# Moving part of the activation-form sums of the attention phase from the vector engine to GpSimd

A Trainium2 kernel in raw Bass, reviewed for correctness before it was run.

## The reference

~~~python
import math
import jax, jax.numpy as jnp
from jax import lax
import numpy as np
D_MODEL = 1024
BATCH = 1
SEQ = 1024
DEPTH = 2
N_MIXERS = 2
N_A_LAYERS = (DEPTH + 1) // 2
N_B_LAYERS = DEPTH // 2
A_HEADS = 16
A_HEAD_DIM = 64
A_WIDTH = A_HEADS * A_HEAD_DIM
DILATION_PAIRS = ((128, 1), (512, 4), (2048, 16))
N_DIL = len(DILATION_PAIRS)
A_QBLOCK = 128
A_IN_COLS = N_DIL * 3 * A_WIDTH + A_WIDTH
SSM_INNER = 2 * D_MODEL
SSM_HEAD_DIM = 64
SSM_HEADS = SSM_INNER // SSM_HEAD_DIM
SSM_STATE = 128
SSM_GROUPS = 4
SSM_CONV = 5
SSM_CHUNK = 128
SSM_CONV_DIM = SSM_INNER + 2 * SSM_GROUPS * SSM_STATE
SSM_IN_COLS = SSM_INNER + SSM_CONV_DIM + 2 * SSM_HEADS
DEEPNORM_ALPHA = (2 * DEPTH) ** 0.25
DEEPNORM_BETA = (8 * DEPTH) ** -0.25
LN_EPS = 1e-5
RMS_EPS = 1e-5
kernel_name = "hybrid_dilated_attn_ssd_encoder"
def _layer_norm(x, g, b):
    xf = x.astype(jnp.float32)
    mu = jnp.mean(xf, axis=-1, keepdims=True)
    var = jnp.mean(jnp.square(xf - mu), axis=-1, keepdims=True)
    y = (xf - mu) * lax.rsqrt(var + LN_EPS) * g.astype(jnp.float32) + b.astype(jnp.float32)
    return y.astype(x.dtype)
def _rms_norm(x, g):
    xf = x.astype(jnp.float32)
    y = xf * lax.rsqrt(jnp.mean(jnp.square(xf), axis=-1, keepdims=True) + RMS_EPS)
    return (y * g.astype(jnp.float32)).astype(x.dtype)
def _alibi_slopes(n):
    return jnp.asarray(2.0 ** (-8.0 * (np.arange(n, dtype=np.float32) + 1.0) / n), dtype=jnp.float32)
def _dilated_group(q, k, v, window, dil, slopes):
    bsz, s, h, dh = q.shape
    length = s // dil
    radius = window // (2 * dil)
    qb = math.gcd(length, A_QBLOCK)
    nblk = length // qb
    span = qb + 2 * radius
    def to_sub(t):
        return t.reshape(bsz, length, dil, h, dh).transpose(0, 2, 3, 1, 4)
    qs = to_sub(q).reshape(bsz, dil, h, nblk, qb, dh)
    pad = ((0, 0), (0, 0), (0, 0), (radius, radius), (0, 0))
    kp = jnp.pad(to_sub(k), pad)
    vp = jnp.pad(to_sub(v), pad)
    idx = np.arange(nblk)[:, None] * qb + np.arange(span)[None, :]
    kb = kp[:, :, :, idx]
    vb = vp[:, :, :, idx]
    scores = jnp.einsum('bdhnqe,bdhnke->bdhnqk', qs, kb).astype(jnp.float32) / math.sqrt(dh)
    delta = np.arange(span)[None, :] - radius - np.arange(qb)[:, None]
    keypos = np.arange(nblk)[:, None, None] * qb + np.arange(span)[None, None, :] - radius
    valid = (np.abs(delta)[None] <= radius) & (keypos >= 0) & (keypos < length)
    dist = jnp.asarray(np.abs(delta) * dil, dtype=jnp.float32)
    alibi = -slopes[:, None, None] * dist[None]
    scores = jnp.where(valid, scores + alibi[None, None, :, None], -jnp.inf)
    m = jnp.max(scores, axis=-1, keepdims=True)
    p = jnp.exp(scores - m)
    z = jnp.sum(p, axis=-1, keepdims=True)
    o = jnp.einsum('bdhnqk,bdhnke->bdhnqe', p.astype(v.dtype), vb) / z.astype(v.dtype)
    lse = (m + jnp.log(z))[..., 0]
    o = o.reshape(bsz, dil, h, length, dh).transpose(0, 3, 1, 2, 4).reshape(bsz, s, h, dh)
    lse = lse.reshape(bsz, dil, h, length).transpose(0, 3, 1, 2).reshape(bsz, s, h)
    return o, lse
def _dilated_attention_mixer(h, w_in, w_out):
    bsz, s, _ = h.shape
    proj = h @ w_in
    qkv = proj[..., :N_DIL * 3 * A_WIDTH].reshape(bsz, s, N_DIL, 3, A_HEADS, A_HEAD_DIM)
    gate = proj[..., N_DIL * 3 * A_WIDTH:]
    slopes = _alibi_slopes(A_HEADS)
    outs, lses = [], []
    for g, (window, dil) in enumerate(DILATION_PAIRS):
        o, l = _dilated_group(qkv[:, :, g, 0], qkv[:, :, g, 1], qkv[:, :, g, 2], window, dil, slopes)
        outs.append(o)
        lses.append(l)
    wts = jax.nn.softmax(jnp.stack(lses, axis=-1), axis=-1).astype(h.dtype)
    o = jnp.einsum('bshg,bshgd->bshd', wts, jnp.stack(outs, axis=3))
    y = o.reshape(bsz, s, A_WIDTH) * jax.nn.silu(gate)
    return y @ w_out
def _segsum_exp(a_cum):
    t = a_cum.shape[-1]
    mask = np.tril(np.ones((t, t), dtype=bool))
    diff = a_cum[..., :, None] - a_cum[..., None, :]
    return jnp.where(mask, jnp.exp(jnp.where(mask, diff, 0.0)), 0.0)
def _ssd_scan(x, dt, a, bm, cm):
    bsz, s, h, p = x.shape
    g, n = bm.shape[-2:]
    rep = h // g
    nc = s // SSM_CHUNK
    xf = x.astype(jnp.float32)
    xg = (xf * dt[..., None]).reshape(bsz, nc, SSM_CHUNK, g, rep, p)
    bc = bm.astype(jnp.float32).reshape(bsz, nc, SSM_CHUNK, g, n)
    cc = cm.astype(jnp.float32).reshape(bsz, nc, SSM_CHUNK, g, n)
    ac = (dt * a).reshape(bsz, nc, SSM_CHUNK, h).transpose(0, 3, 1, 2)
    a_cum = jnp.cumsum(ac, axis=-1)
    lmat = _segsum_exp(a_cum).reshape(bsz, g, rep, nc, SSM_CHUNK, SSM_CHUNK)
    cb = jnp.einsum('bclgn,bcsgn->bgcls', cc, bc)
    y_diag = jnp.einsum('bgrcls,bcsgrp->bclgrp', cb[:, :, None] * lmat, xg)
    decay_states = jnp.exp(a_cum[..., -1:] - a_cum).reshape(bsz, g, rep, nc, SSM_CHUNK)
    states = jnp.einsum('bcsgn,bgrcs,bcsgrp->bcgrpn', bc, decay_states, xg)
    chunk_decay = jnp.moveaxis(jnp.exp(a_cum[..., -1]).reshape(bsz, g, rep, nc), 3, 0)
    def step(hstate, inp):
        dec, st = inp
        return hstate * dec[..., None, None] + st, hstate
    h0 = jnp.zeros((bsz, g, rep, p, n), jnp.float32)
    _, h_prev = lax.scan(step, h0, (chunk_decay, jnp.moveaxis(states, 1, 0)))
    h_prev = jnp.moveaxis(h_prev, 0, 1)
    out_decay = jnp.exp(a_cum).reshape(bsz, g, rep, nc, SSM_CHUNK)
    y_off = jnp.einsum('bclgn,bcgrpn,bgrcl->bclgrp', cc, h_prev, out_decay)
    return (y_diag + y_off).reshape(bsz, s, h, p)
def _ssd_mixer(h, w_in, conv_w, conv_b, dt_bias, a_log, d_skip, norm_w, w_out):
    bsz, s, _ = h.shape
    proj = h @ w_in
    z = proj[..., :SSM_INNER]
    xbc = proj[..., SSM_INNER:SSM_INNER + SSM_CONV_DIM]
    dt_raw = proj[..., SSM_INNER + SSM_CONV_DIM:].astype(jnp.float32)
    half = SSM_CONV // 2
    xbc = lax.conv_general_dilated(
        xbc, conv_w[:, None, :].astype(xbc.dtype), window_strides=(1,), padding=[(half, half)],
        dimension_numbers=('NWC', 'WIO', 'NWC'), feature_group_count=SSM_CONV_DIM)
    xbc = jax.nn.silu(xbc + conv_b)
    xs = xbc[..., :SSM_INNER].reshape(bsz, s, SSM_HEADS, SSM_HEAD_DIM)
    bm = xbc[..., SSM_INNER:SSM_INNER + SSM_GROUPS * SSM_STATE].reshape(bsz, s, SSM_GROUPS, SSM_STATE)
    cm = xbc[..., SSM_INNER + SSM_GROUPS * SSM_STATE:].reshape(bsz, s, SSM_GROUPS, SSM_STATE)
    dtb = dt_bias.astype(jnp.float32)
    dt_f = jax.nn.softplus(dt_raw[..., :SSM_HEADS] + dtb[0])
    dt_b = jax.nn.softplus(dt_raw[..., SSM_HEADS:] + dtb[1])
    a = -jnp.exp(a_log.astype(jnp.float32))
    y_f = _ssd_scan(xs, dt_f, a[0], bm, cm)
    flip = lambda t: jnp.flip(t, axis=1)
    y_b = flip(_ssd_scan(flip(xs), flip(dt_b), a[1], flip(bm), flip(cm)))
    y = y_f + y_b + d_skip.astype(jnp.float32)[:, None] * xs.astype(jnp.float32)
    y = y.astype(h.dtype).reshape(bsz, s, SSM_INNER) * jax.nn.silu(z)
    y = _rms_norm(y, norm_w)
    return y @ w_out
def setup_inputs(seed: int = 0) -> dict:
    key = jax.random.key(seed)
    ks = jax.random.split(key, 20)
    f32 = jnp.float32
    nrm = lambda k, shape, scale: jax.random.normal(k, shape, f32) * scale
    x = jax.random.normal(ks[0], (BATCH, SEQ, D_MODEL), f32)
    c = jax.random.normal(ks[1], (BATCH, D_MODEL), f32)
    ada_w = nrm(ks[2], (DEPTH, D_MODEL, 3 * D_MODEL), D_MODEL ** -0.5)
    ada_b = nrm(ks[3], (DEPTH, 3 * D_MODEL), 0.02)
    ln_g = 1.0 + nrm(ks[4], (DEPTH, D_MODEL), 0.02)
    ln_b = nrm(ks[5], (DEPTH, D_MODEL), 0.02)
    a_w_in = nrm(ks[6], (N_A_LAYERS, D_MODEL, A_IN_COLS), D_MODEL ** -0.5)
    a_w_out = nrm(ks[7], (N_A_LAYERS, A_WIDTH, D_MODEL), DEEPNORM_BETA * A_WIDTH ** -0.5)
    b_w_in = nrm(ks[8], (N_B_LAYERS, D_MODEL, SSM_IN_COLS), D_MODEL ** -0.5)
    b_conv_w = nrm(ks[9], (N_B_LAYERS, SSM_CONV, SSM_CONV_DIM), SSM_CONV ** -0.5)
    b_conv_b = nrm(ks[10], (N_B_LAYERS, SSM_CONV_DIM), 0.02)
    dt0 = jnp.exp(jax.random.uniform(ks[11], (N_B_LAYERS, 2, SSM_HEADS), f32,
                                     math.log(1e-3), math.log(1e-1)))
    b_dt_bias = dt0 + jnp.log(-jnp.expm1(-dt0))
    b_a_log = jnp.log(jax.random.uniform(ks[12], (N_B_LAYERS, 2, SSM_HEADS), f32, 1.0, 16.0))
    b_d = 1.0 + nrm(ks[13], (N_B_LAYERS, SSM_HEADS), 0.02)
    b_norm_w = 1.0 + nrm(ks[14], (N_B_LAYERS, SSM_INNER), 0.02)
    b_w_out = nrm(ks[15], (N_B_LAYERS, SSM_INNER, D_MODEL), DEEPNORM_BETA * SSM_INNER ** -0.5)
    return {"x": x, "c": c, "ada_w": ada_w, "ada_b": ada_b, "ln_g": ln_g, "ln_b": ln_b,
            "a_w_in": a_w_in, "a_w_out": a_w_out,
            "b_w_in": b_w_in, "b_conv_w": b_conv_w, "b_conv_b": b_conv_b,
            "b_dt_bias": b_dt_bias, "b_a_log": b_a_log, "b_d": b_d,
            "b_norm_w": b_norm_w, "b_w_out": b_w_out}
def reference(x, c, ada_w, ada_b, ln_g, ln_b, a_w_in, a_w_out,
              b_w_in, b_conv_w, b_conv_b, b_dt_bias, b_a_log, b_d, b_norm_w, b_w_out):
    cond = jax.nn.silu(c)
    for i in range(DEPTH):
        mod = cond @ ada_w[i] + ada_b[i]
        shift, scale, gate = jnp.split(mod, 3, axis=-1)
        h = x * (1.0 + scale[:, None, :]) + shift[:, None, :]
        j = i // N_MIXERS
        if i % N_MIXERS == 0:
            y = _dilated_attention_mixer(h, a_w_in[j], a_w_out[j])
        else:
            y = _ssd_mixer(h, b_w_in[j], b_conv_w[j], b_conv_b[j], b_dt_bias[j],
                           b_a_log[j], b_d[j], b_norm_w[j], b_w_out[j])
        x = _layer_norm(DEEPNORM_ALPHA * x + gate[:, None, :] * y, ln_g[i], ln_b[i])
    return x
_drawn_inputs = setup_inputs
def setup_inputs(seed=0):
    import zlib
    import numpy as np
    out = dict(_drawn_inputs(seed))
    spreads = {}
    factors = {'ada_b': 4.64, 'b_conv_b': 8.0, 'b_d': 8.0, 'b_norm_w': 8.0}
    for name, (base, spread) in spreads.items():
        noise = np.random.default_rng([zlib.crc32(name.encode()), seed]).standard_normal(out[name].shape)
        drawn = base * np.exp(spread * noise) if base else spread * noise
        out[name] = __import__('jax').numpy.asarray(drawn.astype(out[name].dtype))
    for name, factor in factors.items():
        out[name] = (out[name] * factor).astype(out[name].dtype)
    return out
~~~

## The kernel before

This version passed the check below.

Parts that the change does not touch are left out, as marked.

~~~python
from contextlib import ExitStack
import concourse.bass as bass
from concourse import mybir
F32 = mybir.dt.float32
F32R = mybir.dt.float32r
ALU = mybir.AluOpType
ACT = mybir.ActivationFunctionType
P = 128
SEQ = 1024
D = 1024
KT = D // P
HALF = 512
DEPTH = 2
ALPHA = (2 * DEPTH) ** 0.25
LN_EPS = 1e-5
RMS_EPS = 1e-5
HEADS, HD = 16, 64
PAIRS = HEADS // 2
DILS = (1, 4, 16)
RADIUS = 64
MASKED = -2.0 ** 100
KC0 = SEQ + 2 * RADIUS
VT2, Q2, K2, VT0, Q0, K0, GATE, VT1, Q1, K1 = range(10)
TILE_GROUP = {VT2: (2, 2), Q2: (2, 0), K2: (2, 1), VT0: (0, 2), Q0: (0, 0), K0: (0, 1),
              VT1: (1, 2), Q1: (1, 0), K1: (1, 1)}
UNITS = 20
KS = KT // 2
A11, A12, A22, S1, S2, S3, S4 = range(7)
FIRST_DUOS = ((Q0, K0), (VT0, Q1))
DUOS_OF_TILES = ((K1, VT1), (Q0, K2), (Q2, VT2), (K0, GATE), (VT0, Q1))
LAST_DUOS = ((K1, VT1), (Q2, K2), (GATE, VT2))
AHEAD = (Q0, K0, VT0, Q1)
FIRST_UNITS = len(FIRST_DUOS)
NT_UNITS = FIRST_UNITS + 5 * (PAIRS - 1) + len(LAST_DUOS)
EVENTS, SUMS, FORMS = 7, 8, 7
# ... lines 36 to 85 left out
def attention_phase(nc, io, keep):
    with ExitStack() as ctx:
        def sb(name, shape, dt=F32):
            return ctx.enter_context(nc.sbuf_tensor(name, shape, dt))
        def ps(name, shape):
            return ctx.enter_context(nc.psum_tensor(name, shape, F32))
        def sem(name):
            return nc.alloc_semaphore(name)
# ... lines 94 to 98 left out
        with nc.sbuf_tensor("y_split", [P, 2, 2, KT, P], F32R) as y_split:
            pass
        with nc.sbuf_tensor("w_f_raw", [P, 3, 2, KS, P], F32) as w_f_raw:
            pass
        w_f = sb("w_f", [P, 3, 2, KS, P], F32R)
        temps = sb("temps", [P, 2, HALF])
        with nc.sbuf_tensor("y_last", [P, 2, SEQ], F32R) as y_last:
            pass
        qk2 = sb("qk2", [P, 2, SEQ])
        with nc.sbuf_tensor("a_slot1", [P, 2 * SEQ], F32) as a_slot1:
# ... lines 109 to 114 left out
        with nc.sbuf_tensor("a_slot2", [P, 2 * SEQ], F32) as a_slot2:
# ... lines 116 to 118 left out
        with nc.sbuf_tensor("a_slot3", [P, 2 * SEQ], F32) as a_slot3:
# ... lines 120 to 138 left out
        AR = 4
        a_ring = [num[:, 0:2].rearrange("p a c -> p (a c)"), a_slot1[:], a_slot2[:], a_slot3[:]]
        QUARTER = 2 * P
        a_rows = [t.rearrange("p (k s c) -> p k s c", k=4, s=2) for t in a_ring]
        EIGHTH = 4 * D // 8
        GATE_EIGHTHS = D // EIGHTH
# ... lines 145 to 147 left out
        NE = EIGHTH // P
        NR = len(n_ring)
        sums, wide = qk2[:, 1], qk2[:, 0]
        hs_hi, hs_lo, hs_raw = (keep[t] for t in ("forms_hi", "forms_lo", "forms_raw"))
        hs = (hs_hi, hs_lo)
        ua, va = temps[:, 0, :], temps[:, 1, :]
        SLOTS = (0, 1, 2, 0, 1, 0, 2)
        PRODUCTS = (A11, A12, S3, S2, A22, S1, S4)
        HIGHS = (A11, A12, S3, A22, S1, S2, S4)
        LOWS = (A11, A12, S3, S2, A22, S1, S4)
# ... lines 158 to 163 left out
        PAIR_BANKS = [tp[:, i % 2, 8 * (i // 2):8 * (i // 2) + 8] for i in range(KT // 2)]
        h_ring = [prob[:].rearrange("p a c -> p (a c)"), probT[:].rearrange("p a c -> p (a c)"), gate[:],
                  v12[:].rearrange("p a c -> p (a c)")]
        th = v0_flat.rearrange("p (h c) -> p h c", h=2)
# ... lines 168 to 174 left out
        MT = SEQ // P
        PP_FULL_END = EVENTS * NT_UNITS
        PP_FREE_END = 4 * NT_UNITS
# ... lines 178 to 192 left out
        col_full, mods_ready = sem("col_full"), sem("mods_ready")
        h_made, h_hi, h_lo = [sem("h_made0"), sem("h_made1")], sem("h_hi"), sem("h_lo")
        gate_out = sem("gate_out")
        w_rounded, t_made, w_ready = sem("w_rounded"), sem("t_made"), sem("w_ready")
# ... lines 197 to 212 left out
        DUOS = UNITS // 2
        V_AT = {0: 0, 3: 1, 8: 2}
# ... lines 215 to 225 left out
        T_EVENTS = t_events()
        NT = len(T_EVENTS)
        T_AT = {e: n for n, e in enumerate(T_EVENTS)}
        T_LAST = {e: n for n, e in enumerate(t_events(True))}
        T0 = 0
        CZ_IN = 16 * 3
# ... lines 232 to 237 left out
        def programs(block, after):
            @block.sync
            def _(sp):
# ... lines 241 to 316 left out
                def load_xT(k):
                    if k >= 4:
                        sp.wait_ge(h_lo, FORMS * ((k - 4) // 2) + FORMS)
                    sp.dma_start(h_ring[k % 4], io["xT"][:, k, :]).then_inc(x_in[k // 2], 16)
                load_rows(0)
                for n in range(2):
# ... lines 323 to 370 left out
                def load_w_out(k):
                    if k == 0:
                        sp.wait_ge(t_made, 3 * NT_UNITS)
                    elif k == 1:
                        sp.wait_ge(w_ready, FORMS * NT_UNITS)
                    else:
# ... lines 377 to 396 left out
                for k in range(2, KT):
                    load_w_out(k)
                    load_y(k)
                sp.wait_ge(t_free, T0 + NT * j + (T_LAST[("e", 0)] + 3))
                for g in range(2):
                    stats_out(g)
                sp.wait_ge(stats_sent, 16 * 9 * j + 16 * 8)
                for g in range(2):
                    stats_in(g)
                sp.wait_ge(t_free, T0 + NT * j + (T_LAST[("s", 0)] + 3))
                stats_out_2()
                sp.wait_ge(stats_sent, 16 * 9 * j + 16 * 9)
                stats_in(2)
                rows_out(j)
                rows = io["merge_rows"].rearrange("g (h t) -> h g t", h=2)
                for h in range(2):
                    sp.dma_start(wide_last[HD * h:HD * h + HD], rows[h].partition_broadcast(HD)).then_inc(wide_in[0], 16)
                for dst, src in ((gate_r, io["gate_row"][0]), (lng_r, io["ln_g"][0]), (lnb_r, io["ln_b"][0])):
                    sp.dma_start(dst, src.partition_broadcast(P)).then_inc(rows_in, 16)
                sp.wait_ge(lo_done, KT)
                for m in range(2):
                    load_x(m)
                sp.wait_ge(last_lo, 2)
                after["load"](sp, 0)
                after["load_constants"](sp)
                for m in range(MT):
                    if m + 2 < MT:
                        load_x(m + 2)
                    sp.wait_ge(out_ready, m + 1)
                    sp.dma_start(io["x1"][m], x1[:, m]).then_inc(out_sent, 16)
                    if m == 1:
                        after["load"](sp, 1)
            @block.gpsimd
            def _(pool):
                def rest(out, x, hi):
                    return nc.gpsimd.tensor_tensor(out, x, hi.bitcast(F32), ALU.subtract)
                def low_part(n, i, x):
                    hi, lo = (w_f[:, SLOTS[i], s] for s in range(2))
                    pool.wait_ge(w_rounded, FORMS * n + (i + 1))
                    rest(lo, x, hi).then_inc(w_ready, 1)
                def raw_form(i):
                    return w_f_raw[:, SLOTS[i], 1]
                def early_forms(n):
                    first = isinstance(n, int) and n == 0
                    low_part(n, 0, B11)
                    low_part(n, 1, B21)
                    pool.wait_ge(w_in[1], 16 * n + 16)
                    if not first:
                        pool.wait_ge(pp_full, EVENTS * n)
                    nc.gpsimd.tensor_tensor(raw_form(2), B22, B12, ALU.subtract).then_inc(t_made, 1)
                    pool.wait_ge(t_made, 3 * n + 1)
                    nc.gpsimd.tensor_tensor(B12, B12, B11, ALU.subtract).then_inc(p_step, 1)
                    low_part(n, 2, raw_form(2))
                def middle_forms(n):
                    pool.wait_ge(p_step, 2 * n + 1)
                    pool.wait_ge(pp_full, EVENTS * n + 1)
                    nc.gpsimd.tensor_tensor(raw_form(3), B22, B12, ALU.subtract).then_inc(t_made, 1)
                    low_part(n, 3, raw_form(3))
                    pool.wait_ge(w_ready, FORMS * n + 2)
                    nc.gpsimd.tensor_tensor(B21, B21, B22, ALU.subtract).then_inc(p_step, 1)
                    pool.wait_ge(p_step, 2 * n + 2)
                    pool.wait_ge(pp_full, EVENTS * n + 2)
                    nc.gpsimd.tensor_tensor(raw_form(4), B21, B12, ALU.add).then_inc(t_made, 1)
                    low_part(n, 4, raw_form(4))
                def weigh(j, g):
                    dst = sums if g == 0 else wide
                    pool.wait_ge(wide_in[min(g, 1)], (32 * j + 32, 64 * j + 32, 64 * j + 64)[g])
                    pool.wait_ge(o_free, DUOS * j + 1 + (4, 8, 10)[g])
                    nc.gpsimd.tensor_tensor(dst, dst, num[:, g, :], ALU.mult).then_inc(num_used, 1)
                def add_share(j, g):
                    pool.wait_ge(num_used, 3 * j + 4 + g)
                    if g == 2:
                        pool.wait_ge(g_step, 2 * j + 1)
                    nc.gpsimd.tensor_tensor(sums, sums, wide, ALU.add).then_inc(g_step, 1)
                def gated_sum(j):
                    pool.wait_ge(g_step, 2 * j + 2)
                    pool.wait_ge(gate_done, 2 * j + 2)
                    y = wide.rearrange("p (m i r) -> p r m i", r=16, m=SEQ // P)
                    a, b = (t.rearrange("p (r m i) -> p r m i", r=16, m=SEQ // P) for t in (sums, gate[:]))
                    nc.gpsimd.tensor_tensor(y, a, b, ALU.mult).then_inc(y_done, 1)
                def forms(n):
                    early_forms(n)
                    middle_forms(n)
                    low_part(n, 5, B12)
                    low_part(n, 6, B22)
                after["begin"](pool)
                pool.memset(ones[:], 1.0).then_inc(ones_set, 1)
                pool.memset(wide, 0.0).then_inc(y_done, 1)
                pool.sem_inc(num_used, 3)
                early_forms(0)
                middle_forms(0)
                low_part(0, 5, B12)
                low_part(0, 6, B22)
                for n in range(1, 4):
                    forms(n)
                for j in range(PAIRS - 1):
                    for i in range(3):
                        forms(5 * j + (4 + i))
                    n = 5 * j + 7
                    forms(n)
                    weigh(j, 0)
                    weigh(j, 1)
                    add_share(j, 1)
                    n = 5 * j + 8
                    early_forms(n)
                    middle_forms(n)
                    weigh(j, 2)
                    low_part(n, 5, B12)
                    add_share(j, 2)
                    low_part(n, 6, B22)
                    gated_sum(j)
                forms(NT_UNITS - 1)
                for k in range(KT):
                    pool.wait_ge(hi_done, k + 1)
                    nc.gpsimd.tensor_tensor(wo_lo[:, k, :], w_raw[:, k % 2].rearrange("p k c -> p (k c)"),
                                            wo_hi[:, k, :].bitcast(F32), ALU.subtract).then_inc(lo_done, 1)
                pool.wait_ge(rows_in, 48)
                for m in range(MT - 1):
                    pool.wait_ge(normed, m + 1)
                    nc.gpsimd.tensor_tensor(x1[:, m], x1[:, m], lng_r, ALU.mult).then_inc(scaled, 1)
                    pool.wait_ge(scaled, m + 1)
                    nc.gpsimd.tensor_tensor(x1[:, m], x1[:, m], lnb_r, ALU.add).then_inc(out_ready, 1)
                    if m in (1, 3):
                        after["split_lo"](pool, m // 2, m // 2)
            @block.tensor
            def _(pe):
                def product(n, i, bank, blocks=range(KS)):
                    (w1, w2), (h1, h2) = ([w_f[:, SLOTS[i], s] for s in range(2)],
                                          [h[:, PRODUCTS[i]] for h in hs])
                    for b in blocks:
                        for t, (w, h) in enumerate(((w1, h1), (w1, h2), (w2, h1))):
                            last = nc.tensor.matmul(bank, w[:, b], h[:, b], start=b == 0 and t == 0,
                                                    stop=b == KS - 1 and t == 2)
                    if blocks[-1] == KS - 1:
                        last.then_inc(pp_full, 1)
                def first_half(n):
# ... lines 533 to 669 left out
                pair_sums(0)
                for i in range(1, KS):
                    pair_sums(i)
                    beginning(i - 1)
                beginning(KS - 1)
                lows_done(KS - 1, S2)
                fourth_product(0)
                pe.wait_ge(h_lo, FORMS * KS)
                second_half(0)
                first_half(1)
                scores(0, 0)
                second_half(1)
                FIRST_TILE_AT = {8: (0, 1, 2), 9: (3, 4, 5, 6)}
                READY = {0: 6, 1: 12, 2: 20}
# ... lines 684 to 704 left out
                def pair(j):
                    for d in range(DUOS):
                        n = 5 * j + (FIRST_UNITS + d // 2)
                        stretch(j, d, T_AT)
                        if d == DUOS - 1:
                            scores(j + 1, 0)
                            new_stats(j, T_AT)
                            second_half(n, lambda: duo_values(j, DUOS - 1, T_AT))
                        elif d % 2:
                            second_half(n)
                        else:
# ... lines 716 to 739 left out
                for m in range(1, 4):
                    if m == 1:
                        pe.wait_ge(s_free, UNITS * PAIRS + 2)
                    elif m == 2:
                        pe.wait_ge(t_free, T0 + NT * (PAIRS - 1) + (T_LAST[("s", 0)] + 4))
                    else:
# ... lines 746 to 763 left out
            def _(act):
                def round_form(n, i):
                    first = isinstance(n, int) and n == 0
                    if i == 0:
                        act.wait_ge(w_in[0], 16 * n + 16)
                        if not first:
                            act.wait_ge(pp_full, EVENTS * n - 1)
                    elif i in (2, 3, 4):
                        act.wait_ge(t_made, 3 * n + (i - 1))
                    elif i == 5:
                        act.wait_ge(pp_full, EVENTS * n + 4)
                    x = (B11, B21, w_f_raw[:, 2, 1], w_f_raw[:, 0, 1], w_f_raw[:, 1, 1], B12, B22)[i]
# ... lines 776 to 778 left out
                def evacuate(j, src, kind, half, scale_col):
# ... lines 780 to 801 left out
                    if g == 0 and which > 0:
                        if half == 0:
                            if which == 1:
                                put(buf[:, SEQ + RADIUS:KC0], src[:, 0:RADIUS])
                            ins = put(buf[:, RADIUS:RADIUS + HALF], src)
                        elif which == 1:
                            put(buf[:, 0:RADIUS], src[:, HALF - RADIUS:HALF])
                            ins = put(buf[:, RADIUS + HALF:RADIUS + SEQ], src)
                        else:
                            put(buf[:, 0:RADIUS], src[:, HALF - RADIUS:HALF])
                            ins = put(buf[:, RADIUS + HALF:SEQ], src[:, 0:HALF - RADIUS])
                    elif g == 0:
                        dst = buf[:].rearrange("p (n r i) -> p n i r", n=8, r=16)
                        ins = put(dst[:, 4 * half:4 * half + 4],
                                  src.rearrange("p (n i r) -> p n i r", n=4, r=16), **kw)
                    elif g == 1 and which == 0:
                        dst = buf[:].rearrange("p (r b a i) -> p b i a r", r=4, b=2, a=4)
                        ins = put(dst[:, half], src.rearrange("p (i a r) -> p i a r", a=4, r=4), **kw)
# ... lines 820 to 835 left out
                def numerators(j, d):
# ... lines 837 to 842 left out
                    if g == 0:
                        dst = num[:, 0, :].rearrange("p (r n i) -> p r n i", r=16, n=8)[:, :, n0:n0 + 2]
                        src = op[:, 0:2 * P].rearrange("p (n r i) -> p r n i", n=2, r=16)
                    elif g == 1:
                        dst = num[:, 1, :].rearrange("p (a r b i) -> p a r b i", a=4, r=4, b=2)[:, :, d - 4]
                        src = op[:, 0:2 * P].rearrange("p (b a i) -> p a b i", b=2, a=4)
# ... lines 849 to 860 left out
                def modulate(k):
                    x_k = h_ring[k % 4]
                    nc.scalar.activation(x_k, x_k, ACT.Identity, bias=mods[:, 0, k:k + 1],
                                         scale=mods[:, 0, KT + k:KT + k + 1]).then_inc(h_made[1], 1)
                for i in range(KS):
                    act.wait_ge(mods_ready, i + 1)
                    act.wait_ge(x_in[i], 32)
                    modulate(2 * i + 1)
                    act.wait_ge(h_made[0], 5 * i + 1)
                    act.wait_ge(h_made[1], i + 1)
                    a, b = h_ring[2 * i % 4], h_ring[(2 * i + 1) % 4]
                    made = {S3: 2, S1: 3, S2: 4, S4: 5}
                    for f in HIGHS:
                        if f in made:
                            act.wait_ge(h_made[0], 5 * i + made[f])
                        x = {A11: a[:, 0:HALF], A12: b[:, 0:HALF], A22: b[:, HALF:SEQ]}.get(f, hs_raw[:, f, i, :])
                        put(hs_hi[:, f, i, :], x).then_inc(h_hi, 1)
                    if i == 0:
# ... lines 879 to 962 left out
                OUT_SPLITS = {6: (0, 1), 7: (2, 3), 8: (4, 5), 9: (6, 7)}
# ... lines 964 to 1011 left out
            def _(dve):
# ... lines 1013 to 1027 left out
                def copy_t(ev, at, par, last_pair=False):
                    dve.wait_ge(t_full, at + 1)
                    if ev[0] == "p":
                        dst, src = probT[:, ev[1] % 2, :], tp[:, par, :]
                    elif ev[0] == "e":
                        dst, src = st[0:64], tp[0:64, par, 0:P]
                    elif ev[0] == "s" and last_pair:
                        dst, src = st[64:96], tp[64:96, par, 0:P]
                    elif ev[0] == "s":
                        dst, src = st[:], tp[0:96, par, 0:P]
                    else:
# ... lines 1039 to 1081 left out
                def differences(ch, j):
# ... lines 1083 to 1085 left out
                    over = cm[:].unsqueeze(1).broadcast_to([32, 3, 64])
                    nc.vector.tensor_tensor(cz[:, 0], cz[:, 0], over, ALU.subtract).then_inc(cd_ready, 1)
                def shares(ch, j):
                    over = cm[:].unsqueeze(1).broadcast_to([32, 3, 64])
# ... lines 1090 to 1130 left out
                                                   ALU.add).then_inc(mods_ready, 1)
                def low_of_h(i, f):
                    dve.wait_ge(h_hi, FORMS * i + HIGHS.index(f) + 1)
                    a, b = h_ring[2 * i % 4], h_ring[(2 * i + 1) % 4]
                    x = {A11: a[:, 0:HALF], A12: b[:, 0:HALF], A22: b[:, HALF:SEQ]}.get(f, hs_raw[:, f, i, :])
                    nc.vector.tensor_tensor(hs_lo[:, f, i, :], x, hs_hi[:, f, i, :].bitcast(F32),
                                            ALU.subtract).then_inc(h_lo, 1)
                def modulate(i):
                    a, k = h_ring[2 * i % 4], 2 * i
                    dve.wait_ge(mods_ready, i + 1)
                    dve.wait_ge(x_in[i], 32)
                    nc.vector.tensor_scalar(a, a, mods[:, 0, KT + k:KT + k + 1], mods[:, 0, k:k + 1], ALU.mult, ALU.add
                                            ).then_inc(h_made[0], 1)
                def difference(i):
                    dve.wait_ge(h_made[0], 5 * i + 1)
                    a = h_ring[2 * i % 4]
                    nc.vector.tensor_tensor(hs_raw[:, S3, i, :], a[:, 0:HALF], a[:, HALF:SEQ],
                                            ALU.subtract).then_inc(h_made[0], 1)
                def sum_of_h(i, f):
                    a, b = ([h_ring[(2 * i + t) % 4][:, n * HALF:(n + 1) * HALF] for n in range(2)] for t in range(2))
                    f1, f2, f4 = (hs_raw[:, f, i, :] for f in (S1, S2, S4))
                    if f == S1:
                        dve.wait_ge(h_made[1], i + 1)
                        ins = nc.vector.tensor_tensor(f1, a[1], b[1], ALU.add)
                    elif f == S2:
                        dve.wait_ge(h_made[0], 5 * i + 3)
                        ins = nc.vector.tensor_tensor(f2, f1, a[0], ALU.subtract)
                    else:
                        dve.wait_ge(h_made[0], 5 * i + 4)
                        ins = nc.vector.tensor_tensor(f4, b[0], f2, ALU.subtract)
                    ins.then_inc(h_made[0], 1)
                dve.wait_ge(b_in, 32)
                for i in range(KS):
                    pair_columns(i)
                    modulate(i)
                    difference(i)
                    sum_of_h(i, S1)
                    low_of_h(i, A11)
                    low_of_h(i, A12)
                    sum_of_h(i, S2)
                    sum_of_h(i, S4)
                    for f in LOWS[2:]:
                        low_of_h(i, f)
                dve.wait_ge(const_in, 64)
                nc.vector.memset(mz[:, 96:P], 0.0).then_inc(s_free, 2)
                ch0 = Chain(dve, v_step, 0)
                ch0.link(nc.vector.tensor_scalar(slope[:], slope[:], -1.0, None, ALU.mult))
                first_sums(0)
                second_sums(0)
                first_sums(1)
                tops(0, 0)
                tops(0, 1)
                second_sums(1)
                def duo(ch, j, d, table, last_pair, beside=None):
                    if d in V_AT:
                        for half in range(2):
                            event(j, ("v", V_AT[d], half), table)
                    if beside:
                        beside()
                    event(j, ("p", 2 * d), table)
                    event(j, ("p", 2 * d + 1), table)
                    if d == 8 and last_pair:
                        event(j, ("e", 0), table)
                    if d == 9:
                        event(j, ("s", 0), table)
                        columns_next(j, table[("s", 0)] % 2).then_inc(t_free, 1)
                        if not last_pair:
                            ch.link(nc.vector.tensor_scalar(slope[:], slope[:], 0.5, None, ALU.mult))
                            tops(j + 1, 0)
                            tops(j + 1, 1)
                    if d < DUOS - 1:
                        tops(j, 2 * d + 2)
                        tops(j, 2 * d + 3)
                def gated(j, half):
                    silu(j, 20 * j + 23 + (1 - half), half)
                NEXT_AT = {5: (0, 1, 2), 6: (3, 4, 5), 7: (6, 7)}
                def next_rows(j, d):
# ... lines 1208 to 1211 left out
                STEPS = 7
                for j in range(PAIRS - 1):
                    ch = Chain(dve, v_step, ch0.n + STEPS * j)
                    for d in range(1, DUOS):
# ... lines 1216 to 1219 left out
                        if d == 8:
                            gated(j, 1)
                            first_sums(n, lambda: gated(j, 0))
                        elif d % 2 == 0:
                            first_sums(n, lambda: next_rows(j, d))
                        elif d == 9:
                            second_sums(n, None, lambda: differences(ch, j))
                        else:
# ... lines 1228 to 1232 left out
                def y_rest(m):
                    dve.wait_ge(y_hi_done, m + 1)
                    src = x1[:, m, 0:(PAIRS - 1) * P].rearrange("p (k t) -> p k t", k=PAIRS - 1)
                    nc.vector.tensor_tensor(y_lo[:, m % 2, 0:PAIRS - 1, :], src,
                                            y_hi[:, m % 2, 0:PAIRS - 1, :].bitcast(F32),
                                            ALU.subtract).then_inc(y_lo_done, 1)
                j = PAIRS - 1
                for d in range(1, DUOS):
# ... lines 1241 to 1278 left out
                def last_rest(half):
                    dve.wait_ge(last_hi, half + 1)
                    cols = slice(half * HALF, (half + 1) * HALF)
                    nc.vector.tensor_tensor(y_last[:, 1, cols].rearrange("p (m t) -> p m t", m=4),
                                            x1[:, 4 * half:4 * half + 4, (PAIRS - 1) * P:PAIRS * P],
                                            y_last[:, 0, cols].bitcast(F32).rearrange("p (m t) -> p m t", m=4),
                                            ALU.subtract).then_inc(last_lo, 1)
                def normalise(m):
                    b, sd = m % 2, ln_sd[:, m % 2]
# ... lines 1288 to 1310 left out
                    else:
                        nc.vector.tensor_scalar(t, t, ln_mv[:, 0:1], sd[:, 2:3], ALU.subtract,
                                                ALU.mult).then_inc(normed, 1)
                y_rest(4)
# ... lines 1315 to 1333 left out
        return programs, {"last_lo": last_lo, "chunk_done": chunk_done, "acc_free": acc_free,
                          "out_ready": out_ready, "out_sent": out_sent, "gate_out": gate_out, "n_set": n_set,
                          "spent": ((hi_done, KT), (lo_done, KT), (pp_full, PP_FULL_END),
# ... lines 1337 to 1340 left out
                                    (g_step, 2 * (PAIRS - 1)), (cd_ready, PAIRS), (ce_ready, PAIRS),
                                    (cw_ready, PAIRS), (scale_set, PAIRS - 1), (h_hi, FORMS * KS), (h_lo, FORMS * KS),
                                    (a_used, KT // 2), (gate_set, 1), (n_used, KT * PAIRS), (h_made[0], 5 * KS),
                                    (h_made[1], KS), (t_made, 3 * NT_UNITS),
                                    (m_step, 4 + KS), (col_full, KT // 2), (mods_ready, KT // 2),
                                    (c_exp, 1), (comb, SUMS * NT_UNITS), (w_ready, FORMS * NT_UNITS),
                                    (w_rounded, FORMS * NT_UNITS), (p_step, 2 * NT_UNITS))}
SSM_INNER = 2 * D
SH = SSM_INNER // HD
NS = 128
GROUPS = 4
GH = SH // GROUPS
TAPS = 5
CH = SEQ // P
XB = 6
# ... lines 1356 to 1370 left out
def state_space_phase(nc, io, keep, first):
    with ExitStack() as ctx:
        def sb(name, shape, dt=F32):
            return ctx.enter_context(nc.sbuf_tensor(name, shape, dt))
        def ps(name, shape):
            return ctx.enter_context(nc.psum_tensor(name, shape, F32))
        def sem(name):
            return nc.alloc_semaphore(f"{name}_s")
        GW = GH * HD
# ... lines 1380 to 1383 left out
        with nc.sbuf_tensor("w_out_lo_z", [P, 4, D], F32R) as w_out_lo_z:
# ... lines 1385 to 1392 left out
        with nc.sbuf_tensor("y_hi_2", [P, 2, KT, P], F32R) as y_hi_2:
            pass
        cbm = sb("cbm", [P, CH, 2, P])
        with nc.sbuf_tensor("w_out_lo_r", [P, 4, D], F32R) as w_out_lo_r:
# ... lines 1397 to 1400 left out
        with nc.sbuf_tensor("y_lo_2", [P, 2, KT, P], F32R) as y_lo_2:
# ... lines 1402 to 1405 left out
        with nc.sbuf_tensor("wd2", [P, 2, GW], F32R) as wd2:
# ... lines 1407 to 1423 left out
        MT = SEQ // P
        KO = 2 * KT
# ... lines 1426 to 1442 left out
        ORDER = [(m, c) for c in range(2) for m in range(3)] + [(m, c) for m in range(3, MT) for c in range(2)]
        AT = {mc: n for n, mc in enumerate(ORDER)}
# ... lines 1445 to 1453 left out
        CG = CH * GH
# ... lines 1455 to 1472 left out
        UNIT_AT = [(0, 0), (1, 0), (0, 1), (1, 1)] + [(f, h) for f in range(2, XB) for h in range(2)]
# ... lines 1474 to 1490 left out
        S, START = {}, {}
        for i, n in enumerate(names):
            S[n], START[n] = first["spent"][i] if i < len(first["spent"]) else (sem(n), 2)
        CONSTS = 16 * 7
# ... lines 1495 to 1520 left out
        LAST = GROUPS - 1
# ... lines 1522 to 1527 left out
        UB = 2 * XB
        NU = 14
        QPS = 6
        UNIT_A = {2: 2, 4: 5, 6: 8}
        UNIT_B = {0: 0, 1: 1, 2: 3, 3: 4, 4: 6, 5: 7, 6: 9, 7: 10}
        SILU = {2: 0, 3: 1, 5: 2, 6: 3, 7: 4}
        SPLIT_EARLY = {0: 1, 4: 4}
        SPLIT_MID = {1: 2, 2: 3, 5: 5, 6: 6}
        SPLIT_TAIL = {0: 7, 2: 8, 4: 9, 6: 10}
        SPLIT_LAST = {0: 1, 2: 2, 4: 3}
# ... lines 1538 to 1560 left out
        def split_lo(pool, n, slot):
            wait(pool, "hi_done", n + 1)
            nc.gpsimd.tensor_tensor(flat(w_lo[:, slot]), flat(w_raw[:]), flat(w_hi[:, slot]).bitcast(F32),
                                    ALU.subtract).then_inc(S["lo_done"], 1)
        def split_hi(act, n, slot):
            act.wait_ge(w_in, 16 * n + 16)
# ... lines 1567 to 1571 left out
        def transpose_x(pe, k, half):
# ... lines 1573 to 1577 left out
            if n >= 4:
                pe.wait_ge(h_made, n - 3 if n < KT else max(n - 1, KT))
            for c in range(4):
                last = nc.tensor.transpose(x_bank(n)[:, c * P:(c + 1) * P],
                                           x1[:, 4 * half + c, k * P:(k + 1) * P], ident[:])
            last.then_inc(t_full, 1)
        def modulate(act, k, half):
# ... lines 1585 to 1588 left out
            nc.scalar.activation(raw[:, k, :], x_bank(n), ACT.Identity, bias=keep["mods"][:, 1, k:k + 1],
                                 scale=keep["mods"][:, 1, KT + k:KT + k + 1]).then_inc(h_made, 1)
        def of_h(name, k, half):
            return keep[name][:, k, half * HALF:(half + 1) * HALF]
        def round_h(act, k, half):
            act.wait_ge(h_made, KT * half + k + 1)
            nc.scalar.activation(of_h("h_hi1", k, half), raw[:, k, :], ACT.Copy).then_inc(h_hi, 1)
        def rest_h(dve, k, half):
            dve.wait_ge(h_hi, KT * half + k + 1)
            nc.vector.tensor_tensor(of_h("h_lo1", k, half), raw[:, k, :], of_h("h_hi1", k, half).bitcast(F32),
                                    ALU.subtract).then_inc(h_lo, 1)
        def round_dt(act):
            act.wait_ge(const_in, CONSTS)
            nc.scalar.activation(wd_hi, wd, ACT.Copy).then_inc(wd_hi_done, 1)
        def rest_dt(dve):
            dve.wait_ge(wd_hi_done, 1)
            nc.vector.tensor_tensor(wd_lo, wd, wd_hi.bitcast(F32), ALU.subtract).then_inc(wd_lo_done, 1)
        after = {"begin": begin, "load": load_w, "load_constants": load_constants, "split_lo": split_lo,
                 "split_hi": split_hi, "transpose_x": transpose_x, "modulate": modulate, "round": round_h,
                 "rest": rest_h, "round_dt": round_dt, "rest_dt": rest_dt}
        def programs(block):
# ... lines 1610 to 1779 left out
            def _(pool):
                def silu(f):
                    wait(pool, "tanh_done", 2 * f + 2)
                    t = th[:].rearrange("p h c -> p (h c)")
                    nc.gpsimd.tensor_tensor(t, t, stage[:, f, :], ALU.mult).then_inc(silu_step, 1)
                    pool.wait_ge(silu_step, f + 1)
                    nc.gpsimd.tensor_tensor(stage[:, f, :], stage[:, f, :], t, ALU.add
# ... lines 1787 to 1856 left out
                def sum_squares(n):
# ... lines 1858 to 1864 left out
                    if c == 0:
                        if m >= 4:
                            pool.wait_ge(tile_full, m - 3)
                        nc.gpsimd.tensor_tensor(slot, sq[:, 0:1], sq[:, 1:2], ALU.add).then_inc(sq_sum, 1)
                        return
                    nc.gpsimd.tensor_tensor(sq[:, 0:1], sq[:, 0:1], sq[:, 1:2], ALU.add).then_inc(sq_sum, 1)
                    pool.wait_ge(sq_sum, n + 1)
                    nc.gpsimd.tensor_tensor(slot, slot, sq[:, 0:1], ALU.add).then_inc(sq_whole, 1)
                def affine(m):
                    t = x_new[m % 2]
                    pool.wait_ge(normed, m + 1)
                    nc.gpsimd.tensor_tensor(t, t, lng_r, ALU.mult).then_inc(scaled, 1)
                    pool.wait_ge(scaled, m + 1)
                    nc.gpsimd.tensor_tensor(t, t, lnb_r, ALU.add).then_inc(out_ready, 1)
                for n in range(8):
                    sum_squares(n)
# ... lines 1881 to 1887 left out
            def _(pe):
# ... lines 1889 to 1962 left out
                wait(pe, "lo_done", 2)
                pe.wait_ge(h_made, KT)
                for k in range(KT):
                    pe.wait_ge(h_lo, k + 1)
# ... lines 1967 to 2106 left out
            def _(act):
# ... lines 2108 to 2343 left out
                SQ_READ = [n + 1 if c == 0 else m + 1 for n, (m, c) in enumerate(ORDER)]
# ... lines 2345 to 2378 left out
            def _(dve):
# ... lines 2380 to 2460 left out
                W = [P, CH, W2]
# ... lines 2462 to 2477 left out
                def sums():
# ... lines 2479 to 2481 left out
                    dve.wait_ge(cum_ready, 1)
                    nc.vector.tensor_tensor(dif, tot_p, cum, ALU.subtract).then_inc(sums_done, 1)
                def by_group(ap, d):
                    return ap[:, :, SH * d:SH * d + SH].rearrange("p c (g h) -> p c g h", g=GROUPS)
# ... lines 2486 to 2541 left out
                STEPS = 7 * XB + 8
# ... lines 2543 to 2613 left out
                def o_rest(k):
# ... lines 2615 to 2617 left out
                    nc.vector.scalar_tensor_tensor(wo_lo(k), o_raw[k % 3], nw[:, k:k + 1], wo_hi(k).bitcast(F32),
                                                   ALU.mult, ALU.subtract).then_inc(o_lo_done, 1)
                def y_rest(n):
                    dve.wait_ge(y_hi_done, n + 1)
                    if n == 1:
                        wait(dve, "pp_full", 20 * LAST + UB + 8)
                    nc.vector.tensor_tensor(y_lo[n % 4], y_raw(n), y_hi[n % 4].bitcast(F32),
                                            ALU.subtract).then_inc(y_lo_done, 1)
                lc = Chain(dve, l_step, 0)
                def normalise(m):
# ... lines 2628 to 2679 left out
def build(nc, io, out):
    def scratch(name, shape):
        return nc.dram_tensor(name, shape, F32, kind="Internal").ap()
# ... lines 2683 to 2692 left out
    with ExitStack() as ctx:
        def held(name, shape, dt=F32, scope=ctx):
            return scope.enter_context(nc.sbuf_tensor(name, shape, dt))
# ... lines 2696 to 2698 left out
        with nc.sbuf_tensor("h_forms_hi", [P, 7, KS, HALF], F32R) as forms_hi:
            keep["forms_hi"] = forms_hi
            for name, dt in (("forms_lo", F32R), ("forms_raw", F32)):
                with nc.sbuf_tensor(f"h_{name}", [P, 7, KS, HALF], dt) as forms:
                    keep[name] = forms
        with nc.sbuf_tensor("w_out_hi", [P, KT, D], F32R) as w_out_hi:
# ... lines 2705 to 2720 left out
def kernel(**inputs):
# ... lines 2722 to 2726 left out
    def given(name, a):
        a = _np.ascontiguousarray(a)
        arrays[f"in_{name}"] = a
        io[name] = nc.dram_tensor(f"in_{name}", a.shape, F32, kind="ExternalInput").ap()
# ... lines 2731 to 2761 left out
    given("sel", _np.tile(_np.eye(2 * GH, dtype=_np.float32), (2, 1)))
# ... lines 2763 to 2766 left out
    given("slope", _np.tile(slope[None, :], (P, 1)).astype(_np.float32))
    given("qscale", _np.concatenate([1 / (8 * rows), 2 / (8 * rows)], 1).astype(_np.float32))
    out = nc.dram_tensor("out", (SEQ // P, P, D), F32, kind="ExternalOutput").ap()
# ... lines 2770 to 2773 left out
~~~

## The change

The start of the attention phase builds seven forms of the modulated input for each pair of row blocks. The three sums S1, S2 and S4 used to run on the vector engine between the roundings. For the middle pairs (`range(1, KS - 1)`) the change runs those sums on GpSimd, which is otherwise waiting for the first products, so that the vector engine can go straight on to the low parts. The semaphore `h_made[0]` keeps its five steps per pair, and GpSimd waits for the pair's difference before its first sum.

~~~diff
--- before.py
+++ after.py
@@ -429,8 +429,23 @@
             @block.gpsimd
             def _(pool):
                 def rest(out, x, hi):
                     return nc.gpsimd.tensor_tensor(out, x, hi.bitcast(F32), ALU.subtract)
+                def sum_of_h(i, f):
+                    a, b = ([h_ring[(2 * i + t) % 4][:, n * HALF:(n + 1) * HALF] for n in range(2)] for t in range(2))
+                    if f == S1:
+                        pool.wait_ge(h_made[0], 5 * i + 2)
+                    f1, f2, f4 = (hs_raw[:, f, i, :] for f in (S1, S2, S4))
+                    if f == S1:
+                        pool.wait_ge(h_made[1], i + 1)
+                        ins = nc.gpsimd.tensor_tensor(f1, a[1], b[1], ALU.add)
+                    elif f == S2:
+                        pool.wait_ge(h_made[0], 5 * i + 3)
+                        ins = nc.gpsimd.tensor_tensor(f2, f1, a[0], ALU.subtract)
+                    else:
+                        pool.wait_ge(h_made[0], 5 * i + 4)
+                        ins = nc.gpsimd.tensor_tensor(f4, b[0], f2, ALU.subtract)
+                    ins.then_inc(h_made[0], 1)
                 def low_part(n, i, x):
                     hi, lo = (w_f[:, SLOTS[i], s] for s in range(2))
                     pool.wait_ge(w_rounded, FORMS * n + (i + 1))
                     rest(lo, x, hi).then_inc(w_ready, 1)
@@ -483,8 +498,11 @@
                 pool.memset(ones[:], 1.0).then_inc(ones_set, 1)
                 pool.memset(wide, 0.0).then_inc(y_done, 1)
                 pool.sem_inc(num_used, 3)
                 early_forms(0)
+                for i in range(1, KS - 1):
+                    for f in (S1, S2, S4):
+                        sum_of_h(i, f)
                 middle_forms(0)
                 low_part(0, 5, B12)
                 low_part(0, 6, B22)
                 for n in range(1, 4):
@@ -1163,13 +1181,16 @@
                 for i in range(KS):
                     pair_columns(i)
                     modulate(i)
                     difference(i)
-                    sum_of_h(i, S1)
+                    here = i in (0, KS - 1)
+                    if here:
+                        sum_of_h(i, S1)
                     low_of_h(i, A11)
                     low_of_h(i, A12)
-                    sum_of_h(i, S2)
-                    sum_of_h(i, S4)
+                    if here:
+                        sum_of_h(i, S2)
+                        sum_of_h(i, S4)
                     for f in LOWS[2:]:
                         low_of_h(i, f)
                 dve.wait_ge(const_in, 64)
                 nc.vector.memset(mz[:, 96:P], 0.0).then_inc(s_free, 2)
~~~

## The check

The check is the build for the chip, then a run in the instruction-level simulator with its race detector on. The run must end, and the outputs must be finite and agree with the reference within bounds. The ways it can end:

A. it passes
B. a data race: two accesses to the same memory (SBUF, PSUM or DRAM) that nothing orders, a PSUM bank conflict among them
C. a semaphore race: a wait that different increments can meet, or an increment or clear that is not ordered with a wait and can change what the wait sees
D. deadlock or hang: instructions wait on each other for ever, whether the build finds the cycle, the simulator stops, or the run times out
E. NaN or inf turns up in an output or on the way
F. wrong values: finite, but they differ from the reference by more than the check allows
G. a read of memory that was never written or still holds another tile's data, or an access out of bounds
H. the build refuses the kernel: no space, an operand or instruction that the hardware rules do not allow, or a check of the builder such as low-precision accumulation
I. the chip stops the program with an error

## The review, before the run

**Counts on `h_made[0]`.** KS is 4, so GpSimd takes i = 1 and 2. Per pair the steps remain modulate (5i+1), difference (5i+2), S1 (5i+3), S2 (5i+4), S4 (5i+5). For i = 1, GpSimd waits for 7, then 8, then 9, and brings the count to 10.

The vector engine's next increment is `modulate(2)`. It follows `low_of_h(1, S4)`, which waits for `h_hi` ≥ 14. ScalarE's rounding of S4 behind that waits for `h_made[0]` ≥ 10. Increments from the two engines therefore cannot swap, and the total stays `5 * KS`. Safe.

**Inputs of the sums.** `5 * i + 2` covers the modulated `a`, and `h_made[1]` ≥ i+1 covers `b`. Both are waited for before S1. Safe.

**Reuse of `h_ring`.** Blocks 6 and 7 overwrite the slots of pair 1 after `h_lo` ≥ 14. That count includes the low part of S4, which lies behind GpSimd's S4. Pair 2's slots are loaded after `h_lo` ≥ 7 and are not loaded again by `load_xT`. Safe.

**Deadlock.** `early_forms(0)` needs `w_rounded` ≥ 3 before GpSimd reaches the sums, and ScalarE needs GpSimd's S1 during i = 1. The rounding of the first weight forms must therefore be finished by the end of ScalarE's `if i == 0:` block, whose body is not shown. That is natural, since `beginning(0)` needs those forms. `middle_forms(0)` waits for `pp_full` ≥ 1, which needs all four pairs' A11, so delaying it costs no progress. Small residual risk.

**Raw and low forms.** `build` creates the two tensors in one loop: `with nc.sbuf_tensor(f"h_{name}", [P, 7, KS, HALF], dt) as forms: keep[name] = forms`. Each context closes before the next opens, so `forms_lo` and `forms_raw` get the same bytes. The same idiom puts `w_f_raw` under `w_f`. Each form takes 4·512·4 = 8 KiB per partition, or 56 KiB per tensor, which gives a reason to overlay them. `low_of_h(i, f)` for a sum is thus an in-place update: it overwrites `hs_raw[:, f, i, :]` with `hs_lo[:, f, i, :]`.

So a raw sum must not be lowered while another sum still has to read it.
- S2 reads raw S1. The low part of S1 comes after the low part of S2 in `LOWS`, and that waits for S2 through ScalarE. Safe.
- S4 reads raw S2: `nc.gpsimd.tensor_tensor(f4, b[0], f2, ALU.subtract)`. The low part of S2 overwrites f2. Its only wait is `h_hi` ≥ 7i + `HIGHS.index(S2)` + 1 = 7i+6. ScalarE's rounding of S2 waits for `h_made[0]` ≥ 5i+4, meaning S2 is made. S4 is step 5i+5, and nothing in this chain waits for it.

Before the change, S4 preceded the `LOWS[2:]` loop in the vector engine's own stream, so the read was issued before the write. Now the reader is on GpSimd and the writer on the vector engine. For i = 1 both chains start from count 9: GpSimd's S4 directly, and ScalarE's rounding followed by the vector write once `h_hi` reaches 13. S4's completion raises the count to 10, which only ScalarE's rounding of S4 (`h_hi` 14) waits for.

The window is real as well. By the Trainium skill's page "ScalarE: Activation LUTs", a 512-element activation with immediates takes about 0.61 µs. By its "GPSIMD Engine Reference", a two-input GpSimd op costs about 2.6 cycles per element, so about 1.1 µs here. The vector write can begin about halfway through S4's read. Even if the simulated timing left the values intact, no semaphore orders the two accesses. Pair 2 repeats it.

**Numerics, dtypes, shapes.** The expressions are the same, fp32, all in SBUF, with 512 columns. GpSimd touches no PSUM. Safe.

**Least trust:** GpSimd's read of `f2` for S4 against `low_of_h(i, S2)` on the vector engine. It lacks a wait for `h_made[0]` ≥ 5i+5.

A 4%, B 89%, C 2%, D 3%, E 0%, F 1%, G 0.5%, H 0.5%, I 0%.

Forecast: B.

## The result

The version failed with a data race.

~~~text
RaceCondition: Single-core race (core 0)
WRITE(h_forms_lo) without proper synchronization with prior op READ(h_forms_raw) which is Pool instruction #15, but this WRITE is only synchronized with Pool instructions through #14.
Prior Instruction I-671 :  PL TensorTensor wait:S[h_made0]>=9 out=[dt.float32@h_forms_raw_set+12800:[[14336, 128], [1, 512]]] in=[dt.float32@v12_set:[[1024, 128], [1, 512]], dt.float32@h_forms_raw_set+8704:[[14336, 128], [1, 512]]] op=AluOpType.subtract  update:S[h_made0]++1
Current Instruction I-10913 : DVE TensorTensor wait:S[h_hi]>=13 out=[dt.float32r@h_forms_lo_set+8704:[[14336, 128], [1, 512]]] in=[dt.float32@h_forms_raw_set+8704:[[14336, 128], [1, 512]], dt.float32@h_forms_hi_set+8704:[[14336, 128], [1, 512]]] op=AluOpType.subtract  update:S[h_lo]++1
~~~

## The repair

A later version passed the same check. Against the failing version:

~~~diff
--- before.py
+++ after.py
@@ -1185,18 +1185,20 @@
                     here = i in (0, KS - 1)
                     if here:
                         sum_of_h(i, S1)
                     low_of_h(i, A11)
                     low_of_h(i, A12)
                     if here:
                         sum_of_h(i, S2)
                         sum_of_h(i, S4)
                     for f in LOWS[2:]:
+                        if f == S2 and not here:
+                            dve.wait_ge(h_made[0], 5 * i + 5)
                         low_of_h(i, f)
                 dve.wait_ge(const_in, 64)
                 nc.vector.memset(mz[:, 96:P], 0.0).then_inc(s_free, 2)
                 ch0 = Chain(dve, v_step, 0)
                 ch0.link(nc.vector.tensor_scalar(slope[:], slope[:], -1.0, None, ALU.mult))
                 first_sums(0)
                 second_sums(0)
                 first_sums(1)
                 tops(0, 0)
~~~

## Why

**The fault.** `build` creates `h_forms_lo` and `h_forms_raw` in one loop, and each context closes before the next opens: `with nc.sbuf_tensor(f"h_{name}", [P, 7, KS, HALF], dt) as forms:`. The tool reports a conflict between a write of `h_forms_lo` and a read of `h_forms_raw`, so the two tensors share bytes. `low_of_h(i, S2)` on the vector engine therefore overwrites the raw S2 that S4 still has to read in `nc.gpsimd.tensor_tensor(f4, b[0], f2, ALU.subtract)`.

**The trip.** A form row holds 7·4·512 = 14336 elements, and form f of pair i starts at 2048f + 512i. S2 is 4 and S4 is 6 in `range(7)`. For i = 1, raw S2 starts at 8704 and raw S4 at 12800.

The message shows both. I-671 on GpSimd reads `h_forms_raw_set+8704` and writes `+12800`. I-10913 on the vector engine writes `h_forms_lo_set+8704`. The waits agree: `h_made0` ≥ 5·1+4 = 9, and `h_hi` ≥ 7·1+5+1 = 13.

**The order of events.**
1. GpSimd finishes S2 and brings `h_made[0]` to 9.
2. That value releases GpSimd's S4. It also releases ScalarE's rounding of S2, which waits for `5 * i + made[f]` = 9.
3. The rounding brings `h_hi` to 13 and releases `low_of_h(1, S2)`.
4. In the printed code the wait for a count of 10, which S4's increment completes, stands only before ScalarE's rounding of S4, which comes later.

The write thus follows GpSimd's S2 but not its S4. This is what the tool means by Pool instructions "through #14" when the reader is #15.

The earlier version ran both sums on the vector engine, where S4 stood before the `LOWS[2:]` loop. In that engine's stream the read was issued before the write, and that version passed the check. The change removed that order of issue and put nothing in its place.

**The repair.** The line that cures it is `dve.wait_ge(h_made[0], 5 * i + 5)`, placed under `if f == S2 and not here:`.
- S4 is the fifth step of its pair, so the write now follows the read.
- The next increment after it, `modulate(i + 1)`, comes later in the vector engine's own stream, so only S4 can complete the count.
- S4 needs nothing that stands behind the new wait, so no cycle arises.
- The condition `not here` covers i = 1 and 2. For i = 0 and 3 the sums are still in the vector engine's stream, ahead of the loop.

This is a real ordering, not a silenced check. The added lines hold nothing else, and the failing version's GpSimd block stays as it was. S1 needs no wait of its own: S2, its reader, is complete before its low part is made.

**Not settled.** The report covers i = 1 only. The same missing order for i = 2 follows from the code and was not reported separately. Whether any value came out wrong in the failing run is not shown.

## On a chip

It could do harm: if the low part of S2 landed before S4 read that block, S4 would come out finite and wrong, and nothing in the code excludes this. The Trainium skill's SBUF page says a vector instruction with two SBUF inputs and a GpSimd instruction that reads SBUF lock each other out, so an S4 that starts first would probably finish before the write, while one held back behind queued vector instructions might lose. This rests on the code and that page; no chip run is shown.

## The review in hindsight

The review was right. The deciding step was to see from `build` that the raw and low forms share bytes and then to ask, for each raw sum, who reads it before it is lowered. For S2 it found the two chains that both start from count 9, and its waits at 9 and 13 are those in the tool's message. The wait it called missing is the line the repair added.

One flaw lies in the side remark that "The vector write can begin about halfway through S4's read." It compared only ScalarE's time with GpSimd's. It left out the lock on the shared SBUF interface: both instructions read SBUF, and the vector one has two SBUF inputs, so a write behind a started S4 would be held off on a chip. It also left out the vector engine's own earlier low parts. The forecast did not depend on the remark, because the review went on to say that no semaphore orders the two accesses whatever the timing.

## What to carry to other kernels

When an instruction moves to another engine, list every conflicting access that it stood before or behind in the old engine's stream, the reads before a later overwrite included, and find a semaphore for each. Moving the increments faithfully can keep the counts right but does not restore a read-before-write order that was never counted. Where two tensors are laid over the same bytes, treat each write of one as an overwrite of the other, and check that every reader's completion is among the writer's waits.
